# A change to a kernel

A Trainium2 kernel in Tile. Each change is traced through the code before it is run; then its result is given, and at the end why.

## The inputs

From the reference program:

~~~python
D_MODEL = 1024
BATCH = 1
SEQ = 512
DEPTH = 2
GRID_W = 64
CTX_LEN = 256
NA_HEADS = 8
HEAD_DIM = 64
NA_WIDTH = NA_HEADS * HEAD_DIM
WIN_H = 8
WIN_W = 16
SG_GROUPS = 4
SG_CHUNK = 128
SG_WIDTH = 512
D_FF = 2816
ROPE_THETA = 10000.0
EPS = 1e-6
N_MOD = 9
Q0, K0, V0 = 0, NA_WIDTH, 2 * NA_WIDTH
U0 = 3 * NA_WIDTH
VS0 = U0 + SG_WIDTH
G0 = VS0 + SG_WIDTH
IN_COLS = G0 + 2 * D_MODEL
kernel_name = "hybrid_na_gmlp_macaron_dit"
_drawn_inputs = setup_inputs
def setup_inputs(seed: int = 0) -> dict:
    key = jax.random.key(seed)
    ks = jax.random.split(key, 24)
    f32 = jnp.float32
    nrm = lambda k, shape, s: jax.random.normal(k, shape, f32) * s
    D, L = D_MODEL, DEPTH
    return {
        "x": nrm(ks[0], (BATCH, SEQ, D), 1.0),
        "c": nrm(ks[1], (BATCH, D), 1.0),
        "ctx": nrm(ks[2], (BATCH, CTX_LEN, D), 1.0),
        "c_ctx": nrm(ks[3], (D,), 1.0),
        "w_ada": nrm(ks[4], (L, D, N_MOD * D), 0.5 * D ** -0.5),
        "b_ada": nrm(ks[5], (L, N_MOD * D), 0.02),
        "norm_g": 1.0 + nrm(ks[6], (L, 3, D), 0.02),
        "w_ff1_up": nrm(ks[7], (L, D, 2 * D_FF), D ** -0.5),
        "w_ff1_down": nrm(ks[8], (L, D_FF, D), D_FF ** -0.5),
        "w_in": nrm(ks[9], (L, D, IN_COLS), D ** -0.5),
        "b_gate": nrm(ks[10], (L, 2 * D), 0.02),
        "rpb": nrm(ks[11], (L, NA_HEADS, 2 * WIN_H - 1, 2 * WIN_W - 1), 0.1),
        "ln_v_g": 1.0 + nrm(ks[12], (L, SG_WIDTH), 0.02),
        "ln_v_b": nrm(ks[13], (L, SG_WIDTH), 0.02),
        "w_s": nrm(ks[14], (L, SG_GROUPS, SG_CHUNK, SG_CHUNK), 0.5 * SG_CHUNK ** -0.5),
        "b_s": 1.0 + nrm(ks[15], (L, SG_GROUPS, SG_CHUNK), 0.02),
        "w_pa": nrm(ks[16], (L, NA_WIDTH, D), NA_WIDTH ** -0.5),
        "w_pb": nrm(ks[17], (L, SG_WIDTH, D), SG_WIDTH ** -0.5),
        "w_o": nrm(ks[18], (L, D, D), D ** -0.5),
        "w_ff2_up": nrm(ks[19], (L, D, 2 * D_FF), D ** -0.5),
        "w_ff2_down": nrm(ks[20], (L, D_FF, D), D_FF ** -0.5),
        "final_g": 1.0 + nrm(ks[21], (D,), 0.02),
    }
def setup_inputs(seed=0):
    import zlib
    import numpy as np
    out = dict(_drawn_inputs(seed))
    spreads = {}
    factors = {'ctx': 2.846,
     'norm_g': 7.295,
     'b_gate': 8.0,
     'rpb': 34.573,
     'ln_v_g': 31.945,
     'ln_v_b': 29.703,
     'b_s': 8.0,
     'final_g': 7.608}
    for name, (base, spread) in spreads.items():
        noise = np.random.default_rng([zlib.crc32(name.encode()), seed]).standard_normal(out[name].shape)
        drawn = base * np.exp(spread * noise) if base else spread * noise
        out[name] = __import__('jax').numpy.asarray(drawn.astype(out[name].dtype))
    for name, factor in factors.items():
        out[name] = (out[name] * factor).astype(out[name].dtype)
    return out
~~~

## The kernel

This version passes the check below. Parts that the changes do not touch are left out, as marked.

~~~python
import numpy as np
import concourse.bacc as bacc
import concourse.bass as bass
import concourse.tile as tile
from concourse import mybir
from concourse.bass_utils import run_bass_kernel_spmd
F32 = mybir.dt.float32
F32R = mybir.dt.float32r
AF = mybir.ActivationFunctionType
ALU = mybir.AluOpType
P = 128
D = 1024
KD = D // P
DEPTH = 2
NX = 512
NC = 256
T = NX + NC
GRID_W = 64
ROWS = NX // GRID_W
HEADS = 8
HD = 64
WIN_W = 16
F = 2816
NF = F // P
EPS = 1e-6
N_MOD = 9
MAINS = ((0, 5), (5, 5), (10, 5), (15, 4))
LAST = (19, 3)
O_LAST = 3
MASKED = -1e30
BIG = 3e38
ROT = 8
EVERY = (2, 3)
LAG_T = 2
LEAD = 3
FIRST = (2, 1, 2)
UP_EVERY = 2
DOWN_EVERY = 2
EXTRAS = (0.88, 0.7, 0.8, 0)
QUIET = 5
START_EXTRAS = 1.05
HOLD = 5
WAITS_END = (1, 2, 3)
AT_END = 5
HOLD_END = 4
DOWN_SHARE = 0.5
LAG_W = 4
WAITS = ((1, 2, 3), (3, 2, 2))
CTX = (NX, NC)
HALVES = ((0, 256), (256, 256))
LAT = (0, NX)
BOTH = (CTX, LAT)
C_ADA = 0
C_NORM = DEPTH * N_MOD * KD
C_GATE = C_NORM + DEPTH * 3 * KD
C_FIN = C_GATE + DEPTH * 16
C_LNG = C_FIN + KD
C_LNB = C_LNG + DEPTH * 4
C_ALL = C_LNB + DEPTH * 4
def row_at(i):
    return 2 * (i % 4) + i // 4
def token_order():
    t2 = np.arange(NX)
    col = (t2 // ROWS - ROT) % GRID_W
    lat = row_at(t2 % ROWS) * GRID_W + col
    i = np.arange(P)
    chunk = (i % 2) * GRID_W + (i // 2 - ROT) % GRID_W
    ctx = np.concatenate([n * P + chunk for n in range(NC // P)])
    return lat, ctx, chunk
def rope_tables():
    lat, _, _ = token_order()
    n_freq = HD // 4
    freqs = (np.float32(10000.0) ** (-np.arange(n_freq, dtype=np.float32) / np.float32(n_freq))).astype(np.float32)
    rows = (lat // GRID_W).astype(np.float32)
    cols = (lat % GRID_W).astype(np.float32)
    ang = np.concatenate([rows[None, :] * freqs[:, None], cols[None, :] * freqs[:, None]], 0).astype(np.float32)
    a64 = ang.astype(np.float64)
    return np.stack(
        [np.tile(np.cos(a64).astype(np.float32), (4, 1)), np.tile(np.sin(a64).astype(np.float32), (4, 1))], 1
    )
def bias_layout(rpb):
# ... lines 82 to 88 left out
    out = np.empty((HEADS, P, 3, 256), np.float32)
    for k, ok in enumerate(kinds):
        g = rpb[:, dr, np.clip(dc, 0, 2 * WIN_W - 2)]
        g = np.where(ok[None], g, np.float32(MASKED))
# ... lines 93 to 95 left out
    return out.reshape(HEADS, P, 768)
def cols_units(w, order=None):
    k, n = w.shape
    return w.reshape(k // P, P, n // P, P).transpose(2, 1, 0, 3).reshape(n // P, P, k)
def close_units(w):
    n = w.shape[0] // P
    return w.reshape(n, P, KD, P).transpose(2, 0, 1, 3).reshape(n, KD, P, P).transpose(0, 2, 1, 3).reshape(n, P, D)
def half_units(w):
    return w.reshape(2, 4, P, 2, 256).transpose(3, 0, 2, 1, 4).reshape(4, P, 1024)
def layout(inp):
    a = {k: np.asarray(v) for k, v in inp.items()}
    lat, ctx, chunk = token_order()
    d = {}
    xt = np.concatenate([a["x"][0][lat], a["ctx"][0][ctx]], 0).T
    d["xt"] = xt.reshape(KD, P, T)
    cond = np.stack([a["c"][0], a["c_ctx"]], -1)
    d["cond"] = cond.reshape(KD, P, 2).transpose(1, 0, 2)
    d["condb"] = np.broadcast_to(cond.T.reshape(2, 1, D), (2, P, D))
    d["ada"] = a["w_ada"].reshape(DEPTH, D, N_MOD, KD, P).transpose(0, 2, 3, 4, 1).reshape(-1, P, D)[2 * KD:]
    d["first"] = a["w_ada"][0][:, :2 * D].reshape(KD, P, 2, KD, P).transpose(3, 1, 0, 2, 4).reshape(KD, P, 2048)
    cols = [
        a["b_ada"].reshape(-1, P), a["norm_g"].reshape(-1, P), a["b_gate"].reshape(-1, P), a["final_g"].reshape(-1, P),
        a["ln_v_g"].reshape(-1, P), a["ln_v_b"].reshape(-1, P),
    ]
    d["cols"] = np.concatenate(cols, 0).T
    up, dm, dl, win, pab, om, ol = [], [], [], [], [], [], []
    e_cols = np.arange(HEADS)[:, None] * HD + 2 * np.arange(32)[None, :]
    qk = np.concatenate([np.concatenate([e_cols[g:g + 4].ravel(), e_cols[g:g + 4].ravel() + 1]) for g in (0, 4)])
    for l in range(DEPTH):
        for n in ("1", "2"):
            u = cols_units(a[f"w_ff{n}_up"][l])
            up.append(np.stack([u[:NF], u[NF:]], 1).reshape(2 * NF, P, D))
            w = a[f"w_ff{n}_down"][l]
            dm.append([cols_units(w[f * P:(f + m) * P]) for f, m in MAINS])
            dl.append(close_units(w[LAST[0] * P:]))
        w = a["w_in"][l]
        q = cols_units(w[:, :512][:, qk])
        k = cols_units(w[:, 512:1024][:, qk])
        win.append(np.concatenate([
            q, k, half_units(w[:, 1024:1536]), cols_units(w[:, 1536:2048]), half_units(w[:, 2048:2560]),
            cols_units(w[:, 2560:]),
        ], 0))
        pab.append(np.concatenate([cols_units(a["w_pa"][l]), cols_units(a["w_pb"][l])], 2))
        om.append(cols_units(a["w_o"][l][:(KD - O_LAST) * P]))
        ol.append(close_units(a["w_o"][l][(KD - O_LAST) * P:]))
    d["up"] = np.concatenate(up, 0)
    for p in range(len(MAINS)):
        d[f"dm{p}"] = np.concatenate([m[p] for m in dm], 0)
    d["dl"] = np.concatenate(dl, 0)
    d["win"] = np.concatenate(win, 0)
    d["pab"] = np.concatenate(pab, 0)
    d["om"] = np.concatenate(om, 0)
    d["ol"] = np.concatenate(ol, 0)
    d["bt"] = np.concatenate([bias_layout(a["rpb"][l]) for l in range(DEPTH)], 0)
    ws = a["w_s"][:, :, chunk][:, :, :, chunk]
    d["ws"] = ws.transpose(0, 3, 1, 2).reshape(DEPTH, P, 512)
    row = lambda v: np.broadcast_to(v.reshape(DEPTH, 1, 512), (DEPTH, P, 512))
    d["bs"] = row(a["b_s"][:, :, chunk])
    d["rope"] = rope_tables().reshape(P, 1024)
    pick = np.zeros((P, 2), np.float32)
    for c in range(2):
        pick[c::32, c] = 1
    d["eye"] = np.concatenate([np.eye(P, dtype=np.float32), pick], 1)
    return {k: np.ascontiguousarray(v) for k, v in d.items()}
class Unit:
    __slots__ = ("src", "n", "split", "raw", "hi", "lo")
    def __init__(self, src, n, split=True):
        self.src, self.n, self.split = src, n, split
        self.raw = self.hi = self.lo = None
class Stream:
    def __init__(self, nc, pool, units, n_raw, n_hi):
        self.nc, self.pool, self.units = nc, pool, units
        self.n_raw, self.n_hi, self.room = n_raw, n_hi, n_raw - 1
        self.loaded = self.ready = self.used = 0
        self.raw_live = self.hi_live = 0
    def advance(self, most=1):
        nc, pool = self.nc, self.pool
        while True:
            moved = False
            if self.ready < self.loaded:
# ... lines 176 to 179 left out
                elif self.hi_live < self.n_hi and most > 0:
                    most -= 1
                    u.hi = pool.tile([P, 1024], F32R, tag="whi", bufs=self.n_hi, name="whi")
                    u.lo = pool.tile([P, 1024], F32R, tag="wlo", bufs=self.n_hi, name="wlo")
                    nc.scalar.copy(out=u.hi[:, :u.n], in_=u.raw[:, :u.n])
                    nc.gpsimd.tensor_tensor(
                        out=u.lo[:, :u.n], in0=u.raw[:, :u.n], in1=u.hi[:, :u.n].bitcast(F32), op=ALU.subtract
# ... lines 187 to 191 left out
            if self.loaded < len(self.units) and self.raw_live < self.room:
                u = self.units[self.loaded]
                u.raw = pool.tile([P, 1024], F32, tag="wraw", bufs=self.n_raw, name="wraw")
# ... lines 195 to 200 left out
    def take(self, units):
        for u in units:
            assert u is self.units[self.used], "weights out of order"
            self.used += 1
        self.advance(max(0, self.used - self.ready))
        assert self.ready >= self.used, "weights not resident"
    def drop(self, units):
        for u in units:
            if u.split:
                self.hi_live -= 1
            else:
                self.raw_live -= 1
        self.advance(0)
class Core:
    def __init__(self, nc, tc, pools, A):
        self.nc, self.tc, self.A = nc, tc, A
        self.const, self.wts, self.big, self.tmp, self.psum, self.dram = pools
        self.tasks = []
        self.side = []
        self.side2 = []
        self.side3 = []
        self.made = {(0, 0), (0, 1)}
        self.extra = []
        self.owed = 0
        self.hold = False
    def t3(self, name, dt=F32):
        return self.big.tile([P, T], dt, tag="t3", bufs=self.n_t3, name=name)
    def ps(self, name="ps"):
        return self.psum.tile([P, 512], F32, tag="ps", bufs=8, name=name)
    def sm(self, n, name, bufs=4):
        return self.tmp.tile([P, n], F32, tag=name, bufs=bufs, name=name)
    def task(self, units, gen, own=False):
        self.tasks.append((units, gen, own))
    def background(self, gen):
        self.side.append(gen)
    def step(self):
        for side in (self.side2, self.side, self.side3):
            if side:
                try:
                    next(side[0])
                except StopIteration:
                    side.pop(0)
    def drain(self):
        while self.side or self.side2:
            self.step()
    def run(self):
        units = [u for us, _, _ in self.tasks for u in us]
        self.stream = Stream(self.nc, self.wts, units, self.n_raw, self.n_hi)
        for us, gen, own in self.tasks:
            if own:
                us = []
            else:
                self.stream.take(us)
            for n in gen() or ():
                for _ in range(1 if n is None else n):
                    self.step()
                self.stream.advance(0 if self.hold else 1)
            self.stream.drop(us)
        self.drain()
    def mm3(self, out, groups, w, xs, first, last):
        nc = self.nc
        wh, wl = w
        xh, xl = xs
        for g, (o, n) in enumerate(groups):
            nc.tensor.matmul(out[g][:, :n], lhsT=wh, rhs=xh[:, o:o + n], start=first, stop=False)
            nc.tensor.matmul(out[g][:, :n], lhsT=wh, rhs=xl[:, o:o + n], start=False, stop=False)
        for g, (o, n) in enumerate(groups):
            nc.tensor.matmul(out[g][:, :n], lhsT=wl, rhs=xh[:, o:o + n], start=False, stop=last)
    def block(self, out, groups, unit, ks, xs, every=4):
        n = len(ks)
        for i in range(n):
            w = (unit.hi[:, ks[i]:ks[i] + P], unit.lo[:, ks[i]:ks[i] + P])
            self.mm3(out, groups, w, xs[i], i == 0, i == n - 1)
            if (i + 1) % every == 0 and i + 1 < n:
                yield
    def setup(self):
        nc, A, const = self.nc, self.A, self.const
        self.cond = const.tile([P, 16], F32, name="cond")
        nc.scalar.dma_start(out=self.cond, in_=A["cond"].rearrange("p k c -> p (k c)"))
        eye = const.tile([P, P + 2], F32, name="eye")
        nc.scalar.dma_start(out=eye, in_=A["eye"])
        self.eye, self.sel2 = eye[:, :P], eye[:, P:]
        self.cols = const.tile([P, C_ALL], F32, name="cols")
        nc.scalar.dma_start(out=self.cols, in_=A["cols"])
        self.ones = const.tile([P, P], F32, name="ones")
        nc.vector.memset(self.ones, 1.0)
        self.silu_c = const.tile([P, 16], F32, name="silu_c")
# ... lines 288 to 294 left out
        self.scale1 = const.tile([P, KD], F32, name="scale1")
# ... lines 296 to 303 left out
        self.mods = [const.tile([P, N_MOD, 2, KD], F32, name=f"mods{l}") for l in range(DEPTH)]
        self.xs = self.dram.tile([KD, P, T], F32, name="xs")
        self.half_gate = const.tile([P, DEPTH * 16], F32, name="half_gate")
    def setup_late(self):
        nc = self.nc
        nc.vector.tensor_scalar(
            out=self.half_gate, in0=self.cols[:, C_GATE:C_GATE + DEPTH * 16], scalar1=0.5, scalar2=None, op0=ALU.mult
        )
    def large(self):
        return [self.const.tile([P, 1024], F32, tag=f"large{i}", name=f"large{i}") for i in range(3)]
    def tables(self):
        nc = self.nc
        *self.bt, self.rope = self.large()
        nc.sync.dma_start(out=self.rope, in_=self.A["rope"])
        for bt in self.bt:
            nc.gpsimd.memset(bt[:, 768:], 0.0)
    def conditions(self):
        nc = self.nc
        *self.condb, self.products = self.large()
        for c in range(2):
            nc.sync.dma_start(out=self.condb[c], in_=self.A["condb"][c])
    def silu_conditions(self):
        for c in range(2):
            self.nc.scalar.activation(out=self.condb[c], in_=self.condb[c], func=AF.Silu)
    def ada_units(self, l, idx):
        nc = self.nc
        m = self.mods[l][:, idx]
        def part(d, unit):
            for c, out in enumerate((self.products, unit.raw)):
                if c:
# ... lines 334 to 343 left out
            yield
        def start(d, unit):
            self.stream.take([unit])
            self.side3.append(part(d, unit))
        def post():
            b = self.cols[:, C_ADA + (l * N_MOD + idx) * KD:][:, :KD]
            for c in range(2):
                nc.vector.tensor_tensor(out=m[:, c], in0=m[:, c], in1=b, op=ALU.add)
            if idx % 3 == 1:
                g = self.cols[:, C_NORM + (l * 3 + idx // 3) * KD:][:, :KD]
                for c in range(2):
                    nc.vector.scalar_tensor_tensor(
                        out=m[:, c], in0=m[:, c], scalar=1.0, in1=g, op0=ALU.add, op1=ALU.mult
                    )
            if idx % 3 == 2:
                nc.vector.tensor_scalar(out=m, in0=m, scalar1=0.5, scalar2=None, op0=ALU.mult)
        units = [Unit(self.A["ada"][(l * N_MOD + idx - 2) * KD + d], 1024, split=False) for d in range(KD)]
        return [((l, idx), ([u], lambda d=d, u=u: start(d, u), True)) for d, u in enumerate(units)]
    def extras(self, n):
        self.owed += n
        while self.owed >= 1:
            self.owed -= 1
            if self.extra:
                self.task(*self.extra.pop(0)[1])
    def require(self, l, idx):
        while self.extra and self.extra[0][0] <= (l, idx):
            self.task(*self.extra.pop(0)[1])
        def rest():
            while self.side3 and (l, idx) not in self.made:
                self.step()
        self.task([], rest)
    def mod(self, l, idx, d, grp):
        assert (l, idx) in self.made, (l, idx)
        return self.mods[l][:, idx, int(grp[0] >= NX), d:d + 1]
# ... lines 378 to 390 left out
    def rowsum(self, box, grp):
        n = grp[1]
        ps = self.ps("ss")
        tiles = box.pop(("sq", grp))
        for i, sq in enumerate(tiles):
            j = i % 4
            self.nc.tensor.matmul(
                ps[32 * j:32 * j + 32, :n], lhsT=self.ones[:, :32], rhs=sq, start=i < 4, stop=i + 4 >= len(tiles),
                skip_group_check=True, tile_position=(0, 32 * j),
            )
        return ps
# ... lines 402 to 405 left out
        for _ in range(waits[0]):
            yield None
        ss = self.rowsum(box, grp)
        rows = self.t3("rows")[:, :n]
        nc.scalar.copy(out=rows, in_=ss[:, :n])
        for _ in range(waits[1]):
            yield None
        ps = self.ps("st")
# ... lines 414 to 424 left out
        for _ in range(waits[2]):
# ... lines 426 to 443 left out
        us = [None] * KD
# ... lines 445 to 465 left out
    def new_h(self):
        return [self.t3("hh", F32R) for _ in range(KD)], [self.t3("hl", F32R) for _ in range(KD)]
    def split(self, name, src, grps):
        nc = self.nc
        hi = self.t3(name + "h", F32R)
        lo = self.t3(name + "l", F32R)
        o, n = grps[0][0], sum(g[1] for g in grps)
        nc.scalar.copy(out=hi[:, o:o + n], in_=src[:, o:o + n])
        nc.vector.tensor_tensor(
            out=lo[:, o:o + n], in0=src[:, o:o + n], in1=hi[:, o:o + n].bitcast(F32), op=ALU.subtract
        )
        return hi, lo
    def residual(self, l, idx, d, grp, ps):
        o, n = grp
        self.nc.vector.scalar_tensor_tensor(
            out=self.x[d][:, o:o + n], in0=ps[:, :n], scalar=self.mod(l, idx, d, grp), in1=self.x[d][:, o:o + n],
            op0=ALU.mult, op1=ALU.add,
        )
    def close(self, l, idx, units, xs, groups, box, after):
        ks = len(xs)
        def gen():
            left = list(units)
            self.nc.scalar.activation(out=self.sm(16, "nw")[:, :1], in_=self.ones[:, :1], func=AF.Sqrt)
            for gi, grp in enumerate(groups):
                if gi:
                    after(gi - 1)
                for d in range(KD):
                    ps = self.ps()
                    for k in range(ks):
                        i, c = divmod(d * ks + k, KD)
                        u = units[i]
                        if gi == 0 and u in left:
                            left.remove(u)
                            self.stream.take([u])
                        w = (u.hi[:, c * P:(c + 1) * P], u.lo[:, c * P:(c + 1) * P])
                        self.mm3([ps], [grp], w, xs[k](), k == 0, k == ks - 1)
                        if gi == len(groups) - 1 and c == KD - 1:
                            self.stream.drop([u])
                    self.residual(l, idx, d, grp, ps)
                    self.square(box, d, grp)
                    if gi == len(groups) - 1 and d >= HOLD:
                        self.hold = True
                    yield 2
            after(len(groups) - 1)
        self.task(units, gen, own=True)
    def opening(self, blocks, groups, h, done):
        def gen():
            out = [{} for _ in blocks]
            left = list(blocks)
            for gi, grp in enumerate(groups):
                self.drain_to(1 - gi)
                for o in out:
                    o[grp] = o[groups[0]][:, grp[0]:] if gi and groups == HALVES else self.ps()
                pairs = [(bi, k) for bi in range(len(blocks)) for k in range(KD)]
                pairs.sort(key=(lambda p: p[1]) if gi else (lambda p: (p[0] > 1, p[1])))
                for i, (bi, k) in enumerate(pairs):
                    u = blocks[bi]
                    if u in left:
                        left.remove(u)
                        self.stream.take([u])
                    self.mm3([out[bi][grp]], [grp], (u.hi[:, k * P:(k + 1) * P], u.lo[:, k * P:(k + 1) * P]),
                             (h()[0][k], h()[1][k]), k == 0, k == KD - 1)
                    if i % 2 == 1:
                        yield
            self.stream.drop(blocks)
            done([[o[g] for g in ((groups[0],) if groups == HALVES else sorted(groups))] for o in out])
        self.task(blocks, gen, own=True)
    def drain_to(self, n):
        while len(self.side) > n:
            self.step()
    def ffn(self, l, f, groups, hbox, xgroups, box, after, start=False):
        A = self.A
# ... lines 538 to 541 left out
        def act(j, out, grps):
            nc = self.nc
            s = self.t3("s")
            for gi, (o, n) in enumerate(grps):
                nc.scalar.activation(out=s[:, o:o + n], in_=out[0][gi][:, :n], func=AF.Silu)
                nc.vector.tensor_tensor(out=s[:, o:o + n], in0=s[:, o:o + n], in1=out[1][gi][:, :n], op=ALU.mult)
            g[j] = self.split("g", s, groups)
        outs = [[] for _ in range(NF)]
        def up(j):
            out = outs[j]
            def gen(u):
                ps = [self.ps() for _ in groups]
                yield from self.block(ps, groups, u, [k * P for k in range(KD)], list(zip(*hbox["h"])), UP_EVERY)
                out.append(ps)
                if len(out) == 2:
                    act(j, out, groups)
                yield
            for u in ups[j][1:] if j == 1 else ups[j]:
                self.task([u], lambda u=u: gen(u))
                self.extras(START_EXTRAS if start and j < 6 else EXTRAS[base])
        def first():
            def done(out):
                act(0, out[:2], groups)
                outs[1].append(out[2])
            self.opening(ups[0] + ups[1][:1], xgroups, lambda: hbox["h"], done)
# ... lines 567 to 570 left out
            def load(d):
                held[d] = [self.t3("ch") for _ in range(3)]
                for i, t in enumerate(held[d]):
                    n = min(KD - 3 * i, 3) * 256
                    nc.sync.dma_start(out=t[:, :n], in_=A["first"][d][:, 768 * i:768 * i + n])
# ... lines 576 to 602 left out
            def gen():
                stream = self.stream
                load(0)
                stream.room = 1
                stream.advance(0)
                load(1)
                stream.room = 2
                stream.advance(0)
                for d in range(KD):
                    for grp in groups:
                        self.square(box, d, grp, nc.vector if grp == CTX else None, False)
                hbox["h"] = self.new_h()
                norms = [self.norm(0, 0, box, hbox["h"], grp, (0, 1, 1), True) for grp in groups]
                step = lambda: [next(n) for n in norms]
                step()
                step()
                stream.advance(1)
                raw(0)
                stream.advance(1)
                step()
                fin(0)
                step()
                step()
                load(2)
                raw(1)
                stream.advance(1)
                stream.take(blocks)
                out = [[self.ps() for _ in groups] for _ in blocks]
                hh, hl = hbox["h"]
                load(3)
                for k in range(KD):
                    for i, (u, ps) in enumerate(zip(blocks, out)):
                        w = (u.hi[:, k * P:(k + 1) * P], u.lo[:, k * P:(k + 1) * P])
                        self.mm3(ps, groups, w, (hh[k], hl[k]), k == 0, k == KD - 1)
                        if i == 0 and k + 1 < KD:
                            fin(k + 1)
                            step()
                            step()
                    if k + 2 < KD:
                        raw(k + 2)
                    if k + 4 < KD:
                        load(k + 4)
                    elif k + 4 == KD:
                        stream.room = stream.n_raw - 1
                    yield 0
                stream.drop(blocks)
                act(0, out[:2], groups)
                outs[1].append(out[2])
                self.cond32 = None
                self.setup_late()
                self.conditions()
                self.silu_conditions()
# ... lines 655 to 661 left out
                def gen(d=d, u=u):
                    ps = [self.ps() for _ in groups]
                    yield from self.block(ps, groups, u, [k * P for k in range(m)], [g[f0 + k] for k in range(m)], DOWN_EVERY)
                    for gi, grp in enumerate(groups):
                        self.residual(l, idx, d, grp, ps[gi])
                    yield
# ... lines 668 to 687 left out
        def slot(d, grp):
            i = d % 3
            if i == 0:
                first["t"] = self.t3("out")
            return first["t"][:, 256 * i:256 * i + 256]
        def out(d, grp):
            o, n = grp
            m = d % 3 + 1
            if m == 3 or d == KD - 1:
                nc.sync.dma_start(
                    out=self.A["out"][d + 1 - m:d + 1, :, o:o + n].rearrange("k p t -> p k t"),
                    in_=first["t"][:, :m * 256].rearrange("p (k t) -> p k t", t=256),
                )
        def scaled(d, grp, r):
            o, n = grp
            nc.vector.scalar_tensor_tensor(
                out=slot(d, grp), in0=self.x[d][:, o:o + n], scalar=gain(d), in1=r, op0=ALU.mult, op1=ALU.mult
            )
            out(d, grp)
# ... lines 707 to 728 left out
    def mixing(self, l, hbox, hgroups, xgroups, box, after):
        nc, A = self.nc, self.A
        groups = (LAT, CTX)
        qgroups = groups if l == 0 else (LAT,)
        wide = T if l == 0 else NX
        win = A["win"][36 * l:36 * l + 36]
        unit = lambda i: Unit(win[i], 1024)
        h = lambda: hbox["h"]
        st = {"qk": {}, "v": {}, "oa": {}, "u": {}, "vs": {}, "ready": set()}
        ks = [k * P for k in range(KD)]
        def spill():
            for d in range(KD):
                nc.gpsimd.dma_start(out=self.xs[d], in_=self.x[d])
# ... lines 742 to 769 left out
        def qk(kind, g):
            us = [unit((0 if kind == "q" else 4) + 2 * g + s) for s in range(2)]
            grps = qgroups if kind == "q" else groups
            def gen():
                out = early.pop((kind, g), [])[:]
                for u in us[len(out):]:
                    ps = [self.ps() for _ in grps]
                    yield from self.block(ps, grps, u, ks, list(zip(*h())), EVERY[l])
                    out.append(ps)
                    yield
                self.side2.append(rope(kind, g, out, grps))
            if (kind, g) == ("k", 0):
                third = unit(0)
                def done(out):
                    early["q", 0] = [out[2][:len(qgroups)]]
                    self.side2.append(rope(kind, g, out[:2], grps))
                self.opening(us + [third], hgroups, h, done)
            else:
                self.task(us[1:] if (kind, g) == ("q", 0) else us, gen)
        def by_token(us, c, ps, at):
            hh, hl = h()
            for k in range(KD):
                u = us[k // 4]
                o = (k % 4) * 256
                wh, wl = u.hi[:, o:o + 256], u.lo[:, o:o + 256]
                for i, (t, w) in enumerate(((hh, wh), (hh, wl), (hl, wh))):
                    nc.tensor.matmul(
                        ps[:, at:at + 256], lhsT=c(t[k]), rhs=w, start=k == 0 and i == 0, stop=k == KD - 1 and i == 2
                    )
        def values(g):
            us = [unit(8 + 2 * g + s) for s in range(2)]
            def gen():
                v = st["v"][g] = [self.t3("v", F32R) for _ in range(4)]
                for tc in range(T // P):
                    ps = self.ps()
                    by_token(us, lambda t: t[:, tc * P:(tc + 1) * P], ps, 0)
                    for hh, m in ((0, 2), (2, 2)) if tc % 3 == 1 else ((0, 4),):
                        i, o = divmod(4 * tc + hh, 6)
                        to = v[i][:, o * P:(o + m) * P].rearrange("p (a z b) -> p a z b", z=2, b=HD)
                        src = ps[:, hh * HD:(hh + m) * HD].rearrange("p (a b) -> p a b", b=HD)
                        nc.scalar.copy(out=to[:, :, 0], in_=src)
                        nc.vector.tensor_tensor(
                            out=to[:, :, 1], in0=src, in1=to[:, :, 0].bitcast(F32), op=ALU.subtract
                        )
                    yield
                st["ready"].add(g)
            self.task(us, gen)
        def restack(head):
            g, hh = divmod(head, 4)
            out = []
            for kind, n in (("q", wide), ("k", T)):
                t = self.t3("rs")
                for i, src in enumerate(st["qk"][kind, g] * 2):
                    nc.sync.dma_start(out=t[32 * i:32 * i + 32, :n], in_=src[32 * hh:32 * hh + 32, :n])
                out.append(t)
            bt = self.bt[head % 2]
            nc.sync.dma_start(out=bt[:, :768], in_=A["bt"][l * HEADS + head])
            return out
        def stacks(raw):
            q, k = raw
            qs, ka, kb = self.t3("qs", F32R), self.t3("ka", F32R), self.t3("kb", F32R)
            nc.scalar.copy(out=qs[:, :wide], in_=q[:, :wide])
            nc.gpsimd.tensor_tensor(
                out=qs[64:, :wide], in0=q[64:, :wide], in1=qs[64:, :wide].bitcast(F32), op=ALU.subtract
            )
            yield None
            nc.scalar.copy(out=ka, in_=k)
            nc.gpsimd.tensor_tensor(out=kb, in0=k, in1=ka.bitcast(F32), op=ALU.subtract)
            yield qs, ka, kb
        def keys(t, i):
            if i == 3:
                return t[:, :NX].rearrange("p (a b) -> p a b", b=P)[:, 0::3]
            return t[:, i * P:(i + 2) * P]
        def scores(item):
# ... lines 844 to 847 left out
            if lat:
# ... lines 849 to 852 left out
                for j, t in enumerate((ka, kb)):
                    nc.tensor.matmul(ps[:, 256:], lhsT=q, rhs=t[:, NX:], start=j == 0, stop=j == 1)
                kind = (1, 0, 0, 2)[i]
                bias = bt[:, kind * 256:].rearrange("p (a b) -> p a b", b=256)[:, 0::3 - kind]
            else:
                q = qs[:, NX + i * P:NX + (i + 1) * P]
                n = 256
                for j, t in enumerate((ka, kb)):
                    nc.tensor.matmul(ps[:, :256], lhsT=q, rhs=t[:, NX:], start=j == 0, stop=j == 1)
                bias = bt[:, 768:].rearrange("p (a b) -> p a b", b=256)
            sp = self.tmp.tile([P, 512], F32, tag="sp", bufs=4, name="sp")
# ... lines 864 to 869 left out
        def powers(item):
            sp, n, w = item["p"], item["n"], item["w"]
            nc.scalar.activation(
                out=sp[:, :n], in_=sp[:, :n], func=AF.Exp, bias=w[:, 0:1], scale=-1.0, accum_out=w[:, 1:2]
            )
        def shares(item):
            sp, n, w = item["p"], item["n"], item["w"]
            nc.vector.reciprocal(out=w[:, 2:3], in_=w[:, 1:2])
            nc.vector.tensor_scalar(out=sp[:, :n], in0=sp[:, :n], scalar1=w[:, 2:3], scalar2=None, op0=ALU.mult)
        def turn(item):
            sp, n = item["p"], item["n"]
            ps = self.ps("pt")
            for j in range(n // P):
                nc.tensor.transpose(ps[:, j * P:(j + 1) * P], sp[:, j * P:(j + 1) * P], self.eye)
            pt = self.tmp.tile([P, 4, 2, P], F32R, tag="pt", bufs=3, name="ptt")
            m = n // P
            src = ps[:, :n].rearrange("p (a b) -> p a b", b=P)
            nc.scalar.copy(out=pt[:, :m, 0], in_=src)
            item["pt"], item["ps"] = pt, src
        def remains(item):
            pt, src = item["pt"], item["ps"]
            m = item["n"] // P
            nc.vector.tensor_tensor(out=pt[:, :m, 1], in0=src, in1=pt[:, :m, 0].bitcast(F32), op=ALU.subtract)
        def weighted(item):
# ... lines 894 to 899 left out
            pt = item["pt"]
            for j, c in enumerate(chunks):
                t, o = divmod(4 * c + hh, 6)
                nc.tensor.matmul(
                    ps[:, :256], lhsT=v[t][:, o * P:(o + 1) * P], rhs=pt[:, j].rearrange("p a b -> p (a b)"),
                    start=j == 0, stop=j == len(chunks) - 1,
                )
            key = 2 * g + hh // 2
            if key not in st["oa"]:
                st["oa"][key] = self.t3("oa")
            oa = st["oa"][key]
            t = self.tmp.tile([P, 2 * P], F32, tag="ot", bufs=1, name="ot")
            nc.scalar.copy(out=t[:64, :], in_=ps[64:, :256])
            nc.vector.tensor_tensor(out=t[:64, :], in0=ps[:64, :256], in1=t[:64, :], op=ALU.add)
            cut = ROT * ROWS
            if not lat:
                parts = ((0, P, NX + i * P),)
            elif i == 3:
                parts = ((0, cut, NX - cut), (cut, P - cut, 0))
            else:
                parts = ((0, P, i * P + cut),)
# ... lines 921 to 924 left out
        def attention():
            ids = [(hd, True, i) for hd in range(HEADS) for i in range(4)]
            if l == 0:
                ids = [(hd, lat, i) for hd in range(HEADS) for lat, n in ((True, 4), (False, 2)) for i in range(n)]
            per = len(ids) // HEADS
            while ("q", 0) not in st["qk"] or ("k", 0) not in st["qk"]:
                yield
            make = stacks(restack(0))
# ... lines 933 to 940 left out
            pipe = []
            for n in range(len(ids) + LAG_W):
                hd = ids[n][0] if n < len(ids) else HEADS
                if hd < HEADS and n % per == 0:
                    while hd // 4 not in st["ready"]:
                        yield
                    cur = nxt
                if hd < HEADS:
                    pipe.append({"id": ids[n], "stack": cur})
                if 0 <= n - 1 < len(ids):
                    shares(pipe[n - 1])
                if hd < HEADS:
                    scores(pipe[n])
                if n >= LAG_W:
                    weighted(pipe[n - LAG_W])
                    pipe[n - LAG_W].clear()
                if 0 <= n - LAG_T < len(ids):
                    turn(pipe[n - LAG_T])
                if hd < HEADS:
                    powers(pipe[n])
                if 0 <= n - LAG_T < len(ids):
                    remains(pipe[n - LAG_T])
                if hd + 1 < HEADS:
                    if n % per == 0:
                        while any((z, (hd + 1) // 4) not in st["qk"] for z in "qk"):
                            yield
                        make = stacks(restack(hd + 1))
# ... lines 968 to 972 left out
        def gating_loads():
            self.wsx = self.const.tile([P, 4, 2, P], F32R, tag="wsx", name="wsx")
            self.off = self.const.tile([P, 512], F32, tag="off", name="off")
            nc.sync.dma_start(out=self.off, in_=A["ws"][l])
        def gating_setup():
            w = self.off.rearrange("p (a b) -> p a b", b=P)
            nc.scalar.copy(out=self.wsx[:, :, 0], in_=w)
            ps = self.ps("off")
            nc.tensor.matmul(ps, lhsT=self.ones, rhs=self.off, start=True, stop=True)
            nc.vector.tensor_tensor(
                out=self.wsx[:, :, 1], in0=w, in1=self.wsx[:, :, 0].bitcast(F32), op=ALU.subtract
            )
            for g in range(4):
                s = slice(g * P, (g + 1) * P)
                b = self.cols[:, C_LNB + l * 4 + g:][:, :1]
                nc.vector.tensor_scalar(out=self.off[:, s], in0=ps[:, s], scalar1=b, scalar2=None, op0=ALU.mult)
        def u_block(f):
            un = unit(12 + f)
            def gen():
                ps = [self.ps() for _ in qgroups]
                yield from self.block(ps, qgroups, un, ks, list(zip(*h())), EVERY[l])
                st["u"][f] = self.t3("u")
                for gi, (o, n) in enumerate(qgroups):
                    nc.scalar.copy(out=st["u"][f][:, o:o + n], in_=ps[gi][:, :n])
                yield
            self.task([un], gen)
        n_ch = wide // P
        def tokens(n):
            if n < 4:
                return lambda t: t[:, n:NX:4]
            return lambda t: t[:, n * P:(n + 1) * P]
        def vs_half(half):
            us = [unit(16 + 2 * half + s) for s in range(2)]
            def gen():
                tiles = st["vs"][half] = [self.t3("vs") for _ in range(wide // 384 + (wide % 384 > 0))]
                for n in range(0, n_ch, 2):
                    ps = self.ps()
                    for i in range(2):
                        by_token(us, tokens(n + i), ps, 256 * i)
                        yield
                    for i in range(2) if n % 3 == 2 else (0,):
                        w = 256 if n % 3 == 2 else 512
                        c = n + i
                        nc.scalar.copy(
                            out=tiles[c // 3][:, (c % 3) * 256:(c % 3) * 256 + w], in_=ps[:, 256 * i:256 * i + w]
                        )
            self.task(us, gen)
        def gate(n, vh, vl):
            lng = self.cols[:, C_LNG + l * 4:][:, :4]
            for gp in range(2):
                ps = self.ps("sg")
                for j in range(2):
                    g = 2 * gp + j
                    for z, v in enumerate((vh, vl)):
                        nc.tensor.matmul(
                            ps[:, j * 256:(j + 1) * 256], lhsT=v[:, g * P:(g + 1) * P],
                            rhs=self.wsx[:, g].rearrange("p a b -> p (a b)"), start=z == 0, stop=z == 1,
                        )
                view = ps.rearrange("p (g z c) -> p g z c", g=2, z=2)
                t = self.t3("gt")
                a = t[:, :256].rearrange("p (g c) -> p g c", g=2)
                nc.scalar.copy(out=a, in_=view[:, :, 1])
                nc.vector.tensor_tensor(out=a, in0=view[:, :, 0], in1=a, op=ALU.add)
                for j in range(2):
                    g = 2 * gp + j
                    s = t[:, j * P:(j + 1) * P]
                    nc.vector.scalar_tensor_tensor(
                        out=s, in0=s, scalar=lng[:, g:g + 1], in1=self.off[:, g * P:(g + 1) * P], op0=ALU.mult, op1=ALU.add
                    )
                    u = tokens(n)(st["u"][g])
                    nc.gpsimd.tensor_tensor(out=u, in0=u, in1=s, op=ALU.mult)
        def gating():
            part = lambda n, half: st["vs"][half][n // 3][:, (n % 3) * 256:][:, :256]
            w = self.sm(104, "lw", 1)
            v = w[:, :12 * n_ch].rearrange("p (n s) -> p n s", s=12)
            ag = w[:, 72:72 + 2 * n_ch].rearrange("p (n s) -> p n s", s=2)
            def gelu(t, n):
                nc.scalar.activation(out=t[:, :n], in_=t[:, :n], func=AF.Gelu_apprx_tanh)
            bs = self.t3("bs")[:, :512]
            nc.sync.dma_start(out=bs, in_=A["bs"][l])
            for i in range(len(st["vs"][0])):
                for half in range(2):
                    gelu(st["vs"][half][i], min(768, 256 * n_ch - 768 * i))
                yield
            for f in range(0, 4, 2):
                for i in range(2):
                    gelu(st["u"][f + i], wide)
                yield
            nc.gpsimd.tensor_tensor(out=self.off, in0=self.off, in1=bs, op=ALU.add)
            bs = None
            for n in range(n_ch):
                for half in range(2):
                    nc.vector.bn_stats(out=v[:, n, 6 * half:6 * half + 6], in_=part(n, half))
                nc.vector.bn_aggr(out=ag[:, n], in_=v[:, n])
                yield
            var, r, q = ag[:, :, 1], w[:, 88:88 + n_ch], w[:, 96:96 + n_ch]
            nc.vector.tensor_scalar(out=var, in0=var, scalar1=EPS, scalar2=None, op0=ALU.add)
            nc.scalar.activation(out=r, in_=var, func=AF.Sqrt)
            yield
            nc.vector.reciprocal(out=r, in_=r)
            nc.vector.tensor_tensor(out=q, in0=r, in1=r, op=ALU.mult)
            nc.vector.tensor_tensor(out=q, in0=q, in1=var, op=ALU.mult)
            nc.vector.tensor_scalar(out=q, in0=q, scalar1=-0.5, scalar2=1.5, op0=ALU.mult, op1=ALU.add)
            nc.vector.tensor_tensor(out=r, in0=r, in1=q, op=ALU.mult)
            yield
            held = None
            for n in range(n_ch + 1):
                pair = None
                if n < n_ch:
                    t = self.t3("vn")
                    for half in range(2):
                        nc.vector.tensor_scalar(
                            out=t[:, 256 * half:256 * half + 256], in0=part(n, half), scalar1=ag[:, n, 0:1],
                            scalar2=r[:, n:n + 1], op0=ALU.subtract, op1=ALU.mult,
                        )
# ... lines 1088 to 1092 left out
                held = pair
            st["vs"].clear()
        def gates(d):
            for s, un in enumerate((unit(20 + d), unit(28 + d))):
                def gen(s=s, un=un):
                    ps = [self.ps() for _ in qgroups]
                    yield from self.block(ps, qgroups, un, ks, list(zip(*h())), EVERY[l])
                    if d == KD - 1 and s:
                        self.drain()
                        h()[0].clear()
                        h()[1].clear()
                        st["ab"] = [self.split("oa", st["oa"].pop(i), ((0, wide),)) for i in range(4)]
                    t = self.t3("ga")
                    b = self.half_gate[:, l * 16 + 8 * s + d:][:, :1]
                    for gi, (o, n) in enumerate(qgroups):
                        nc.scalar.activation(out=t[:, o:o + n], in_=ps[gi][:, :n], func=AF.Tanh, bias=b, scale=0.5)
                    st["g", s, d] = t
                    yield
                self.task([un], gen)
        def join():
            st["ab"] += [self.split("ob", st["u"].pop(i), ((0, wide),)) for i in range(4)]
            st["m"] = {}
        def merge(d):
            un = Unit(A["pab"][l * KD + d], 1024)
            def gen():
                m = st["g", 0, d]
                for s in range(2):
                    ps = [self.ps() for _ in qgroups]
                    yield from self.block(ps, qgroups, un, ks[4 * s:4 * s + 4], st["ab"][4 * s:4 * s + 4], 2)
                    t = st.pop(("g", s, d))
                    for gi, (o, n) in enumerate(qgroups):
                        nc.vector.scalar_tensor_tensor(
                            out=t[:, o:o + n], in0=t[:, o:o + n], scalar=1.0, in1=ps[gi][:, :n], op0=ALU.add, op1=ALU.mult
                        )
                    if s:
                        nc.vector.tensor_tensor(out=m[:, :wide], in0=m[:, :wide], in1=t[:, :wide], op=ALU.add)
                st["m"][d] = self.split("m", m, ((0, wide),))
                yield
            self.task([un], gen)
        def project(d):
            un = Unit(A["om"][l * KD + d], (KD - O_LAST) * P)
            def gen():
                if d == 0:
                    self.x = [None] * KD
                for e in ([0, 1] if d == 0 else [d + 1] if d + 1 < KD else []):
                    self.x[e] = self.t3("x")
                    nc.gpsimd.dma_start(out=self.x[e][:, :wide], in_=self.xs[e][:, :wide])
                ps = [self.ps() for _ in qgroups]
                n = KD - O_LAST
                yield from self.block(ps, qgroups, un, ks[:n], [st["m"][k] for k in range(n)], 2)
                for gi, grp in enumerate(qgroups):
                    self.residual(l, 5, d, grp, ps[gi])
                yield
            self.task([un], gen)
        self.task([], lambda: self.tables())
        qk("k", 0)
        qk("q", 0)
        self.task([], lambda: spill())
        self.task([], lambda: gating_loads())
        values(0)
        self.task([], lambda: self.background(attention()))
        qk("q", 1)
        qk("k", 1)
        vs_half(0)
        self.task([], lambda: gating_setup())
        values(1)
        for f in range(4):
            u_block(f)
        vs_half(1)
        self.task([], lambda: self.background(gating()))
        for d in range(KD):
            gates(d)
        self.task([], lambda: join())
        for d in range(KD):
            merge(d)
        for d in range(KD):
            project(d)
        us = [Unit(A["ol"][l * O_LAST + k], 1024) for k in range(O_LAST)]
        n = KD - O_LAST
        self.close(l, 5, us, [lambda k=k: st["m"][n + k] for k in range(O_LAST)], xgroups, box, after)
def program(nc, tc, A):
    from contextlib import ExitStack
    with ExitStack() as es:
        pools = [
            es.enter_context(tc.tile_pool(name="const", bufs=1)),
            es.enter_context(tc.tile_pool(name="wts", bufs=1)),
            es.enter_context(tc.tile_pool(name="big", bufs=1)),
            es.enter_context(tc.tile_pool(name="tmp", bufs=1)),
            es.enter_context(tc.tile_pool(name="psum", bufs=8, space=bass.MemoryType.PSUM)),
            es.enter_context(tc.tile_pool(name="dram", bufs=1, space=bass.MemoryType.DRAM)),
        ]
        core = Core(nc, tc, pools, A)
        core.n_t3 = 38
        core.n_raw, core.n_hi = 4, 4
        hbox, box = {}, {}
        with tc.manual_schedule():
            core.setup()
            core.extra = [s for l in range(DEPTH) for i in range(2 if l == 0 else 0, N_MOD) for s in core.ada_units(l, i)]
            def then(l, i, groups):
                def after(gi):
                    if gi == 0:
                        hbox["h"] = core.new_h()
                    core.background(core.norm(l, i, box, hbox["h"], groups[gi], WAITS[gi]))
                return after
            both = BOTH
            for l in range(DEPTH):
                grps = (LAT, CTX) if l == 0 else (LAT,)
                xgrps = both if l == 0 else HALVES
                core.ffn(l, 0, (LAT, CTX), hbox, both, box, then(l, 1, both), start=l == 0)
                core.mixing(l, hbox, both, xgrps, box, then(l, 2, xgrps))
                after = then(1, 0, both) if l == 0 else core.finish(xgrps, box)
                core.ffn(l, 1, grps, hbox, xgrps, box, after)
            core.run()
def launch(d):
    nc = bacc.Bacc("TRN2", target_bir_lowering=False, num_devices=1)
    A = {n: nc.dram_tensor(n, a.shape, F32, kind="ExternalInput").ap() for n, a in d.items()}
    A["out"] = nc.dram_tensor("out", (KD, P, NX), F32, kind="ExternalOutput").ap()
    with tile.TileContext(nc) as tc:
        program(nc, tc, A)
    return run_bass_kernel_spmd(nc, [d], core_ids=[0]).results[0]["out"]
def kernel(**inputs):
    lat, _, _ = token_order()
    got = np.asarray(launch(layout(inputs))).reshape(D, NX)
    out = np.empty((1, NX, D), np.float32)
    out[0, lat] = got.T
    return out
~~~

## The check

Each version is built for the chip and then run in the instruction-level simulator with its race detector on. The run must end, and the outputs must be finite and agree with the reference within bounds. A version can fail by a data race, a semaphore race, a deadlock, NaN or inf, wrong values, a read of memory that it has not written, or a refusal by the build. The simulator fills memory that was never written with NaN and refuses most reads of bytes that still belong to an earlier tile. Tile gives a tile its slot at its first write; tiles of one tag take their slots in the order in which the code first writes them, while other ready work may be reordered; a deadlock over slots is found when the kernel is built. The race detector takes semaphore waits and drains, with what follows from them, as order. Queue order serves between TensorE's matmuls and transposes, except in the row-tile case below; on another engine it does not order a compute instruction's write after an earlier compute instruction's read, whatever the distance. It also counts as data races, when nothing orders them, two engines on one PSUM bank and 32-partition quadrant, reads included; two matmuls from different row tiles of one tiling mode into one bank and quadrant; and two Pool instructions in which different Q7 cores both read or both write the same 16 partitions, the cores being counted from each operand's start partition. A wait on an engine's compute instruction covers its earlier compute instructions. Most reads of SBUF or PSUM bytes last written under another tensor's name are refused, padding included.

## Change 1, to the kernel above

~~~diff
--- before.py
+++ after.py
@@ -1182,7 +1182,7 @@
             es.enter_context(tc.tile_pool(name="dram", bufs=1, space=bass.MemoryType.DRAM)),
         ]
         core = Core(nc, tc, pools, A)
-        core.n_t3 = 38
+        core.n_t3 = 34
         core.n_raw, core.n_hi = 4, 4
         hbox, box = {}, {}
         with tc.manual_schedule():
~~~

### Trace

1. The diff has one hunk. `core.n_t3 = 38` becomes `core.n_t3 = 34`. It sets `bufs` of tag "t3" in `big.tile([P, T], dt, tag="t3", bufs=self.n_t3, ...)`. Shapes, PSUM banks, other tags and indices stay the same. T = 768, so a slot is 768 × 4 = 3072 bytes per partition, and four slots fewer free 12 KiB. SBUF use only shrinks.

2. Which tiles share the tag? `t3` serves "x" (`self.x[e] = self.t3("x")`), "hh"/"hl" (`new_h`), "s" (`act`), "gh"/"gl" (`split("g", ...)`), "rows", "out", "ch", and in mixing "v", "rs", "qs", "ka", "kb", "oa", "u", "vs", "gt", "vn", "ga", "bs", "ob" and "m". Data types differ, but each tile takes one slot. The question is whether the largest set that must be live together fits in 34.

3. Count in the feed-forward of layer 0 after mixing (`core.ffn(l, 1, ...)`). `project` gives `self.x` eight t3 tiles, d = 0..7. `residual` in the later down blocks reads and rewrites each of them, so all 8 are live throughout. `then(0, 2, ...)` calls `core.new_h()`, which makes `KD` + `KD` = 16 tiles. Every up block reads all 16. Up blocks run for j up to `NF` - 1 = 21, so the 16 stay live until the last one. That is 24 tiles held.

4. Count g. `MAINS` starts with (0, 5), and a main down block calls `self.block(..., [g[f0 + k] for k in range(m)], DOWN_EVERY)` with m = 5 for each output block d. Those matmuls need g[0]..g[4] all made, hi and lo, so 10 tiles are live together before the first group can retire. The lines that order ups against downs are left out, but no order lets such a down block start before its fifth pair exists, and later ups still need h.

5. Run `act` by hand.
   - j = 0: s written, gh written, gl written. Live at the write of gl: 24 + 1 + 2 = 27. Afterwards s can retire, leaving 26.
   - j = 2: 24 + 4 + 3 = 31 at the write of gl, then 30.
   - j = 3: 24 + 6 + 3 = 33, then 32.
   - j = 4: 24 + 8 = 32 held; s takes slot 33, gh takes slot 34, and gl needs a 35th.

6. Can s retire before gl gets its slot? The first write of gl is `nc.vector.tensor_tensor(out=lo[...], in0=src[...], in1=hi[...].bitcast(F32), op=ALU.subtract)`, with `src` = s. The same instruction is the last reader of s and reads gh. The slot must be given before it runs, and s and gh cannot be released until it has run. Neither can give gl its place.

7. Could another tile retire at that point? g[0]..g[3] wait for the down blocks, which also need g[4]. The h tiles wait for the ups of j = 5 and beyond, issued after this group's act in program order; their matmuls read all eight hh and hl. The x tiles wait for residuals of blocks that need g[4]. Everything held depends, directly or through program order of the tag's first writes, on the blocked gl. Tiles left from norms, such as "rows", would only raise the count.

8. Does the old value agree? 35 fits in 38, with three slots for overlap, so the count does not contradict the passing kernel. The first feed-forward shows the same pattern: 16 h tiles from `self.new_h()` and the same g groups. Where its x tiles are first allocated is in left-out setup lines, but step 3 uses the printed reload in `project`, so the finding does not hang on that.

9. Other places, briefly. Early in mixing, 16 h tiles sit beside 8 "v" tiles, the q/k tiles, "oa", "u", "vs" and attention's stacks; parts of attention and rope are left out, so that total is not formed. Races: fewer slots mean more reuse, and Tile generates the waits for it, so a smaller `bufs` opens no unordered access. Capacity: falling use raises no space refusal.

10. Weighing: step 5 is a certain shortage by one slot, on every schedule, since one instruction needs s, gh and gl resident beside 32 pinned tiles. A cycle over slots is found when the kernel is built, before any value is computed. If mixing blocks earlier, the class is the same. The forecast is a deadlock over "t3" slots.

Verdict before the run: it deadlocks (chance of passing: 3 in 100).

### Result

The version deadlocked.

~~~text
DeadlockException: Deadlock detected!
Tile gl_1100 (needed by I-1102, InstTensorTensor from kernel.py::474) is waiting for a slot of tag 't3' of pool 'big' (bufs=34); all of that tag's slots are held by gh_1099, gh_633, gh_712, gh_841, gh_970, gl_634, gl_713, gl_842, gl_971, hh_158, hh_159, hh_160, hh_161, hh_162, hh_163, hh_164, hh_165, hl_166, hl_167, hl_168, hl_169, hl_170, hl_171, hl_172, hl_173, s_1094, x_100, x_102, x_104, x_90, x_92, x_94, x_96, x_98.
Tile wraw_1197 (needed by I-1198, InstDMACopy from kernel.py::195) is waiting for a slot of tag 'wraw' (without tag= or offset=, a tile's tag is its name) of pool 'wts' (bufs=4); all of that tag's slots are held by wraw_1008, wraw_1068, wraw_1155, wraw_939.
If the tiles on a line above must be live at the same time, raise bufs= for their tag or give some of them another tag.
  line 1215, in kernel: got = np.asarray(launch(layout(inputs))).reshape(D, NX)
  line 1210, in launch: with tile.TileContext(nc) as tc:
~~~

## Why change 1 failed

Another version passed the same check. Against the failing version (the hunks that bear on the fault; 3 others are left out):

~~~diff
--- before.py
+++ after.py
@@ -1182,7 +1204,7 @@
             es.enter_context(tc.tile_pool(name="dram", bufs=1, space=bass.MemoryType.DRAM)),
         ]
         core = Core(nc, tc, pools, A)
-        core.n_t3 = 34
+        core.n_t3 = 38
         core.n_raw, core.n_hi = 4, 4
         hbox, box = {}, {}
         with tc.manual_schedule():
~~~

The cause is `core.n_t3 = 34`, which is the `bufs` of tag "t3". The message names the blocked tile `gl_1100` and lists 34 holders: 8 x, 8 hh, 8 hl, five gh (`gh_633`, `gh_712`, `gh_841`, `gh_970`, `gh_1099`), four gl and `s_1094`. That is 8 + 16 + 9 + 1 = 34.

The fifth `act` fills the last slots. It writes s, then `split` writes gh by `nc.scalar.copy`, and I-1102, the subtract that first writes gl, reads both s and gh. Neither can be released before I-1102 has run, and I-1102 needs a 35th slot. The four earlier g pairs wait for a down block over five of them (`MAINS` begins `(0, 5)`), hh and hl are read by the up blocks still to come, and x by `residual`. Nothing held can retire.

The `wraw_1197` line is likely a consequence: the weight stream stands behind the blocked work.

The rule that a tile keeps its slot until its accessors have run comes from the language and the message. The printed hunk, which restores 38, cures the shortage with three slots above 35.

On a chip. The build stops while the instructions are being ordered, so no program exists and nothing reaches a chip.

The trace in hindsight. The forecast was right. Steps 5 and 6 decided it: 32 held tiles plus s and gh fill 34, and the instruction that would free s is the one that needs the next slot. The message lists exactly that set. 

Step 3 places the count in the feed-forward after mixing. The holders include hh_158 and the lowest-numbered x tiles, x_90 to x_104, so the stop is likely in the first feed-forward, which step 8 mentions; the arithmetic is the same there. Steps 4 and 7 rested partly on the left-out order of ups and downs. The doubt about x in left-out setup lines is settled: eight x tiles are held in "t3". The mixing total of step 9 at 34 slots is not run.

To carry over. When a change lowers `bufs` of a shared tag, count the tiles pinned at the fullest point, including an instruction's own inputs beside the output it first writes. If that count exceeds `bufs`, the build deadlocks.
